# A change to a kernel

A Trainium2 kernel in Tile. Each change is traced through the code before it is run; then its result is given, and at the end why.

## The inputs

From the reference program:

~~~python
D_MODEL = 1024
BATCH = 1
SEQ = 512
DEPTH = 1
HEAD_DIM = 64
D_PLE = 256
A_WIDTH = D_MODEL // 2
A_HEADS = A_WIDTH // HEAD_DIM
MOBA_BLOCK = 256
MOBA_TOPK = 3
Q_BLOCK = 128
REL_BUCKETS = 32
REL_MAX_DIST = 128
B_WIDTH = D_MODEL // 4
POOL_WINDOWS = (2, 4, 8, 16)
B_GROUPS = len(POOL_WINDOWS)
B_GROUP = B_WIDTH // B_GROUPS
C_WIDTH = D_MODEL // 4
C_HEADS = C_WIDTH // HEAD_DIM
SGU_CHUNK = 128
D_MIX = A_WIDTH + B_WIDTH + C_WIDTH
IN_WIDTHS = (A_WIDTH,) * 4 + (B_WIDTH,) * 2 + (C_WIDTH,) * 3
D_IN = sum(IN_WIDTHS)
EPS = 1e-6
NEG = -1e30
kernel_name = "hybrid_moba_pool_sgu_trunk"
_drawn_inputs = setup_inputs
def setup_inputs(seed: int = 0) -> dict:
    key = jax.random.key(seed)
    ks = jax.random.split(key, 14)
    f32 = jnp.float32
    T = SGU_CHUNK
    return {
        'x': jax.random.normal(ks[0], (BATCH, SEQ, D_MODEL), f32),
        'p': jax.random.normal(ks[1], (DEPTH, BATCH, SEQ, D_PLE), f32),
        'norm_g': 1.0 + 0.1 * jax.random.normal(ks[2], (DEPTH, D_MODEL), f32),
        'w_in': jax.random.normal(ks[3], (DEPTH, D_MODEL, D_IN), f32) * D_MODEL ** -0.5,
        'w_out': jax.random.normal(ks[4], (DEPTH, D_MIX, D_MODEL), f32) * D_MIX ** -0.5,
        'rel_bias': 0.5 * jax.random.normal(ks[5], (REL_BUCKETS, A_HEADS), f32),
        'pool_w': jax.random.normal(ks[6], (DEPTH, B_GROUPS, B_GROUP, B_GROUP), f32) * B_GROUP ** -0.5,
        'pool_scale': 1.0 + 0.1 * jax.random.normal(ks[7], (DEPTH, B_WIDTH), f32),
        'sgu_w': jax.random.normal(ks[8], (DEPTH, C_HEADS, T, T), f32) * T ** -0.5,
        'sgu_b': 1.0 + 0.1 * jax.random.normal(ks[9], (DEPTH, C_HEADS, T), f32),
        'ple_w': jax.random.normal(ks[10], (DEPTH, D_PLE, D_MODEL), f32) * D_PLE ** -0.5,
        'ple_gate_w': jax.random.normal(ks[11], (DEPTH, D_MODEL, D_MODEL), f32) * D_MODEL ** -0.5,
        'final_g': 1.0 + 0.1 * jax.random.normal(ks[12], (D_MODEL,), f32),
    }
def setup_inputs(seed=0):
    import zlib
    import numpy as np
    out = dict(_drawn_inputs(seed))
    spreads = {}
    factors = {}
    for name, (base, spread) in spreads.items():
        noise = np.random.default_rng([zlib.crc32(name.encode()), seed]).standard_normal(out[name].shape)
        drawn = base * np.exp(spread * noise) if base else spread * noise
        out[name] = __import__('jax').numpy.asarray(drawn.astype(out[name].dtype))
    for name, factor in factors.items():
        out[name] = (out[name] * factor).astype(out[name].dtype)
    return out
~~~

## The kernel

This version passes the check below.

~~~python
import math
from contextlib import ExitStack
import numpy as np
import concourse.bass as bass
import concourse.tile as tile
from concourse import mybir
from concourse.masks import make_identity
from concourse._compat import with_exitstack
F32 = mybir.dt.float32
F32R = mybir.dt.float32r
BF16 = mybir.dt.bfloat16
AF = mybir.ActivationFunctionType
ALU = mybir.AluOpType
P = 128
S = 512
D = 1024
NT = S // P
KD = D // P
HEADS = 8
HD = 64
DP = 256
EPS = 1e-6
BIG = 1e30
WINDOWS = (2, 4, 8, 16)
TW = 640
ORDER = "q0 k0 q1 k1 b0 q2 k2 v0 q3 k3 u0 b1 u1 g6 g7 g4 g5 g0 g1 g2 g3"
UNIT = 5
WARM = 14
PM = 4
PB = 6
LAG = 4
HELD = 6
RATE = 1.6
SS_AT = 3
def bucket_ranges():
    n = np.arange(0, S)
    nf = np.maximum(n, 1).astype(np.float32)
    large = 16 + (np.log(nf / np.float32(16)) / np.float32(math.log(8.0)) * np.float32(16)).astype(np.int32)
    b = np.where(n < 16, n, np.minimum(large, 31))
    out = []
    for v in range(32):
        at = np.nonzero(b == v)[0]
        out.append((int(at[0]), int(at[-1])))
    return out
@with_exitstack
def trunk(ctx: ExitStack, tc: tile.TileContext, t: dict, out: bass.AP):
    nc = tc.nc
    pool = lambda name, **k: ctx.enter_context(tc.tile_pool(name=name, **k))
    const = pool("const", bufs=1)
    wp = pool("wp", bufs=3)
    big = pool("big", bufs=1)
    gen = pool("gen", bufs=21 - PB)
    small = pool("small", bufs=4)
    dram = pool("dram", bufs=1, space=bass.MemoryType.DRAM)
    pm = pool("pm", bufs=PM, space=bass.MemoryType.PSUM)
    pa = pool("pa", bufs=8 - PM, space=bass.MemoryType.PSUM)
    def f(ap):
        return ap.bitcast(F32)
    def bank(p, name):
        return p.tile([P, 512], F32, tag="mm" if p is pm else "at", name=name)
    def temp(name, dt=F32):
        return gen.tile([P, 512], dt, tag="t", name=name)
    def cut_into(hi, lo, raw):
        nc.scalar.activation(hi, raw, AF.Copy)
        nc.vector.tensor_tensor(lo, raw, f(hi), op=ALU.subtract)
    def three(ps, lh, ll, rh, rl, first, last):
        return [lambda: nc.tensor.matmul(ps, lh, rh, start=first, stop=False),
                lambda: nc.tensor.matmul(ps, lh, rl, start=False, stop=False),
                lambda: nc.tensor.matmul(ps, ll, rh, start=False, stop=last)]
    def go(mms, n=UNIT):
        for i, m in enumerate(mms):
            m()
            if i % n == n - 1:
                yield
    def run(mms):
        for m in mms:
            m()
    chunks = {"q": lambda m: [t["wq"][m]], "k": lambda m: [t["wk"][m]], "b": lambda m: [t["wxb"][m]], "u": lambda m: [t["wu"][m]],
              "v": lambda m: [t["wvc"][0], t["wvc"][1]], "g": lambda m: [t["wg"][m]]}
    order = [(z[0], int(z[1])) for z in ORDER.split()]
    gates = [m for z, m in order if z == "g"]
    stream = ([t["wv"][c] for c in range(4)] + [w for z, m in order for w in chunks[z](m)]
              + [t["wo"][m] for m in range(KD)] + [t["wpg"][e, c] for e in range(2) for c in range(4)])
    raws, parts, used = [], [], [0]
    def fetch(upto):
        while len(raws) < min(upto, len(stream)):
            raw = wp.tile([P, 1024], F32, tag="raw", name=f"raw_{len(raws)}")
            nc.sync.dma_start(raw, stream[len(raws)])
            raws.append(raw)
    last_parts, lows = [], []
    def flush():
        for z in lows:
            z()
        lows.clear()
    def low(hi, lo, raw):
        return lambda: nc.vector.tensor_tensor(lo, raw, f(hi), op=ALU.subtract)
    def cut(upto):
        while len(parts) < min(upto, len(stream)):
            j = len(parts)
            fetch(j + 1)
            if j >= len(stream) - 2:
                if not last_parts:
                    last_parts.extend(big.tile([P, 2, 1024], F32R, tag=n, name=f"last_{n}") for n in ("ph", "pl"))
                hi, lo = (z[:, j - len(stream) + 2, :] for z in last_parts)
            else:
                hi, lo = (wp.tile([P, 1024], F32R, tag=n, name=f"{n}_{j}") for n in ("hi", "lo"))
            nc.scalar.activation(hi, raws[j], AF.Copy)
            lows.append(low(hi, lo, raws[j]))
            parts.append((hi, lo))
    def take(n=1, ahead=3):
        j = used[0]
        used[0] += n
        flush()
        cut(max(j + n, j + ahead))
        if n > 1:
            flush()
        fetch(len(parts) + 3 - len(lows))
        return parts[j] if n == 1 else parts[j:j + n]
    zero = const.tile([P, 256], BF16, name="zero")
    nc.vector.memset(zero, 0.0)
    pl_raw = [wp.tile([P, 1024], F32, tag="raw", name=f"raw_{n}") for n in ("pT", "plw0", "plw1")]
    first = [slice(0, 256), slice(256, 512), slice(512, 1024)]
    for ks in first:
        nc.sync.dma_start(pl_raw[0][:, ks], t["pT"][:, ks])
        nc.sync.dma_start(pl_raw[1][:, ks], t["plw"][0][:, ks])
    nc.sync.dma_start(pl_raw[2], t["plw"][1])
    cols = const.tile([P, 10], F32, name="cols")
    nc.sync.dma_start(cols, t["cols"])
    relT = const.tile([HEADS, 32], F32, name="relT")
    nc.sync.dma_start(relT, t["relT"])
    xt = [big.tile([P, D], F32, tag="A", name=f"x_{j}", bufs=4) for j in range(4)]
    xk = [xt[k // 2][:, (k % 2) * 512:(k % 2 + 1) * 512] for k in range(KD)]
    for k in range(4):
        nc.sync.dma_start(xk[k], t["xT"][k])
    ident = const.tile([P, P], F32, name="ident")
    make_identity(nc, ident)
    flip = const.tile([P, P], F32, name="flip")
    nc.gpsimd.memset(flip, 0.0)
    nc.gpsimd.affine_select(flip, flip, pattern=[[1, P]], compare_op=ALU.not_equal, fill=1.0, base=-(P - 1), channel_multiplier=1)
    half = const.tile([P, 4], F32, name="half")
    nc.vector.memset(half, -0.5)
    ones = const.tile([P, 1], F32, name="ones")
    nc.vector.memset(ones, 1.0)
    warm = bank(pm, "ps_warm")
    for _ in range(WARM):
        nc.tensor.matmul(warm[:, :256], zero[:, :P], zero, start=True, stop=True)
    tab = big.tile([HEADS, TW], F32, tag="ph", name="tab")
    nc.gpsimd.memset(tab, BIG)
    neg = const.tile([HEADS, 32], F32, name="neg")
    nc.gpsimd.tensor_scalar(neg, relT, -1.0, None, op0=ALU.mult)
    for b, (lo_d, hi_d) in enumerate(bucket_ranges()):
        n = hi_d - lo_d + 1
        a = 511 - hi_d
        nc.gpsimd.tensor_copy(tab[:, a:a + n], neg[:, b:b + 1].to_broadcast([HEADS, n]))
    tab_d = dram.tile([HEADS, TW], F32, name="tab_d")
    hth = big.tile([P, KD, S], F32R, tag="acth", name="hn_hi")
    htl = big.tile([P, KD, S], F32R, tag="actl", name="hn_lo")
    def gain(k):
        nc.scalar.activation(hth[:, k, :], xk[k], AF.Copy, scale=cols[:, k:k + 1])
        nc.vector.scalar_tensor_tensor(htl[:, k, :], xk[k], cols[:, k:k + 1], f(hth[:, k, :]), op0=ALU.mult, op1=ALU.subtract)
    pth, ptl = (wp.tile([P, 1024], F32R, tag=n, name=f"{n}_pT") for n in ("hi", "lo"))
    wh0, wl0 = (wp.tile([P, 1024], F32R, tag=n, name=f"{n}_plw0") for n in ("hi", "lo"))
    wh1, wl1 = (wp.tile([P, 1024], F32R, tag=n, name=f"{n}_plw1") for n in ("hi", "lo"))
    ple = [big.tile([P, D], F32, tag="ple", name=f"ple_{i}", bufs=4) for i in range(NT)]
    def ple_mm(ps, i, k, wh, wl, a=0, b=512):
        c = slice(k * 512 + i * P, k * 512 + (i + 1) * P)
        ks = slice(k * 512 + a, k * 512 + b)
        run(three(ps[:, a:b], pth[:, c], ptl[:, c], wh[:, ks], wl[:, ks], k == 0 and a == 0, k == 1 and b == 512))
    ps0 = [bank(pa, f"ps_ple0{i}") for i in range(NT)]
    for ks in first:
        cut_into(pth[:, ks], ptl[:, ks], pl_raw[0][:, ks])
        cut_into(wh0[:, ks], wl0[:, ks], pl_raw[1][:, ks])
    for i, a in ((0, 0), (1, 0), (2, 0), (3, 0), (0, 256), (1, 256), (2, 256), (3, 256)):
        ple_mm(ps0[i], i, 0, wh0, wl0, a, a + 256)
    for i, a in ((0, 0), (0, 256), (1, 0), (1, 256), (2, 0), (2, 256), (3, 0), (3, 256)):
        ple_mm(ps0[i], i, 1, wh0, wl0, a, a + 256)
    fetch(1)
    for k in (4, 5):
        nc.sync.dma_start(xk[k], t["xT"][k])
    fetch(2)
    for k in (6, 7):
        nc.sync.dma_start(xk[k], t["xT"][k])
    cut_into(wh1, wl1, pl_raw[2])
    fetch(3)
    nc.sync.dma_start(tab_d, tab)
    gain(0)
    gain(1)
    for i in range(NT):
        nc.scalar.activation(ple[i][:, :512], ps0[i], AF.Copy)
        if i == 1:
            cut(1)
            flush()
    gain(2)
    gain(3)
    fetch(4)
    bias = []
    for h in range(HEADS):
        b_t = big.tile([P, 512], F32, tag="B", name=f"bias_{h}", bufs=8)
        nc.sync.dma_start(b_t, bass.AP(tensor=tab_d.tensor, offset=tab_d.offset + h * TW, ap=[[1, P], [1, 512]]))
        bias.append(b_t)
    for i in range(NT):
        ps = bank(pm, f"ps_ple1{i}")
        for k in range(2):
            ple_mm(ps, i, k, wh1, wl1)
        gain(4 + i)
        nc.vector.tensor_copy(ple[i][:, 512:], ps)
    rstd = const.tile([P, NT], F32, name="rstd")
    rbc = temp("rbc")
    sq_t = [temp(f"sq_{k}") for k in range(KD)]
    def square(k):
        nc.scalar.activation(sq_t[k], xk[k], AF.Square)
    def add_up(eng, a, b):
        eng.tensor_tensor(a, a, b, op=ALU.add)
    def row_scale():
        ps = bank(pm, "ps_ss")
        for i in range(NT):
            nc.tensor.matmul(ps[:, i:i + 1], sq_t[7][:, i * P:(i + 1) * P], ones, start=True, stop=True)
        ms = const.tile([P, NT], F32, name="ms")
        nc.vector.tensor_scalar(ms, ps[:, :NT], 1.0 / D, EPS, op0=ALU.mult, op1=ALU.add)
        nc.gpsimd.tensor_tensor(rstd, ms, half, op=ALU.pow)
    def row_scale_wide():
        ps = bank(pm, "ps_rbc")
        for i in range(NT):
            nc.tensor.matmul(ps[:, i * P:(i + 1) * P], rstd[:, i:i + 1].to_broadcast([P, P]), ident, start=True, stop=True)
        nc.scalar.activation(rbc, ps, AF.Copy)
    def rescale(k):
        hn = temp(f"hn_{k}")
        nc.vector.scalar_tensor_tensor(hn, xk[k], cols[:, k:k + 1], rbc, op0=ALU.mult, op1=ALU.mult)
        nc.scalar.activation(hth[:, k, :], hn, AF.Copy)
        return low(hth[:, k, :], htl[:, k, :], hn)
    def value(i):
        v_t = big.tile([P, D], F32R, tag="A", name=f"v_{i}", bufs=4)
        v4 = v_t.rearrange("p (m b c) -> p m b c", b=4, c=HD)
        src = vps[i].rearrange("p (m e c) -> p m e c", e=2, c=HD)
        nc.scalar.activation(v4[:, :, 0::3, :], src, AF.Copy, scale=rstd[:, i:i + 1])
        for e in range(2):
            nc.vector.scalar_tensor_tensor(v4[:, :, 1 + e, :], src[:, :, e, :], rstd[:, i:i + 1], f(v4[:, :, 3 * e, :]),
                                           op0=ALU.mult, op1=ALU.subtract)
        vst.append(v_t)
    vst = []
    vps = [bank(pa, f"ps_v{i}") for i in range(NT)]
    for k in range(KD):
        if k % 2 == 0:
            wh, wl = take(ahead=2)
            flush()
        if k == 0:
            for z in range(4):
                square(z)
            add_up(nc.gpsimd, sq_t[0], sq_t[1])
            add_up(nc.gpsimd, sq_t[0], sq_t[2])
        elif k == 1:
            square(4)
            square(5)
            add_up(nc.vector, sq_t[4], sq_t[3])
            add_up(nc.vector, sq_t[5], sq_t[4])
        elif k == 2:
            square(6)
            square(7)
            add_up(nc.vector, sq_t[6], sq_t[5])
            add_up(nc.vector, sq_t[7], sq_t[6])
            add_up(nc.vector, sq_t[7], sq_t[0])
        elif k >= 5:
            for z in ((0, 1, 2), (3,), (4, 5))[k - 5]:
                lows.append(rescale(z))
                if len(lows) > 1:
                    lows.pop(0)()
        kk = k % 2
        for i in range(NT):
            run(three(vps[i], hth[:, k, i * P:(i + 1) * P], htl[:, k, i * P:(i + 1) * P],
                      wh[:, kk * 512:(kk + 1) * 512], wl[:, kk * 512:(kk + 1) * 512], k == 0, k == KD - 1))
        if k == SS_AT:
            row_scale()
        if k == SS_AT + 1:
            row_scale_wide()
    for k in (6, 7):
        lows.append(rescale(k))
        lows.pop(0)()
    flush()
    sg_raw = temp("sg_raw")
    nc.sync.dma_start(sg_raw, t["sgT"])
    sgb = const.tile([P, 2, P], F32, name="sgb")
    for h in range(4):
        nc.sync.dma_start(sgb[(h % 2) * HD:(h % 2 + 1) * HD, h // 2, :],
                          bass.AP(tensor=t["sgb"].tensor, offset=t["sgb"].offset + h * P, ap=[[0, HD], [1, P]]))
    pw_raw = temp("pw_raw")[:, :256].rearrange("p (m q) -> p m q", m=2)
    nc.gpsimd.memset(pw_raw, 0.0)
    for g in range(4):
        r = slice((g % 2) * HD, (g % 2 + 1) * HD)
        nc.sync.dma_start(pw_raw[r, g // 2, r], t["pw"][g])
    inv = const.tile([P, 2], F32, name="inv")
    icnt = const.tile([P, 2, 16], F32, name="icnt")
    cnt = const.tile([P, 16], F32, name="cnt")
    nc.gpsimd.iota(cnt, pattern=[[1, 16]], base=1, channel_multiplier=0, allow_small_or_imprecise_dtypes=True)
    nc.gpsimd.affine_select(sg_raw.rearrange("p (h q) -> p h q", q=P), sg_raw.rearrange("p (h q) -> p h q", q=P),
                            pattern=[[0, 4], [1, P]], compare_op=ALU.is_ge, fill=0.0, base=0, channel_multiplier=-1)
    sgh = const.tile([P, 4 * P], F32R, name="sgh")
    sgl = const.tile([P, 4 * P], F32R, name="sgl")
    pwh = const.tile([P, 2, P], F32R, name="pwh")
    pwl = const.tile([P, 2, P], F32R, name="pwl")
    def prepare():
        cut_into(sgh, sgl, sg_raw)
        cut_into(pwh, pwl, pw_raw)
        for g, w in enumerate(WINDOWS):
            r = slice((g % 2) * HD, (g % 2 + 1) * HD)
            nc.vector.memset(inv[r, g // 2:g // 2 + 1], 1.0 / w)
            nc.vector.tensor_scalar(icnt[r, g // 2, :], cnt[r], float(w), None, op0=ALU.min)
        nc.vector.reciprocal(icnt, icnt)
    qk, probs, sums, score, heads, yat = {}, {}, {}, {}, {}, {}
    def project(name):
        wh, wl = take()
        ps = bank(pm, f"ps_{name}")
        mms = []
        for k in range(KD):
            w1, w2 = wh[:, k * P:(k + 1) * P], wl[:, k * P:(k + 1) * P]
            mms += three(ps, w1, w2, hth[:, k, :], htl[:, k, :], k == 0, k == KD - 1)
        return ps, mms
    side, progress = [], [0]
    def make_q(m):
        ps, mms = project(f"q{m}")
        yield from go(mms)
        b3 = lambda ap: ap.rearrange("p (i q) -> p i q", q=P)
        r = [slice(e * HD, (e + 1) * HD) for e in range(2)]
        def chain():
            while progress[0] < 2 * NT * (m - 1):
                yield
            st = [gen.tile([P, 512], F32R, tag="q", name=f"qs_{2 * m + e}", bufs=4) for e in range(2)]
            sc = -1.0 / math.sqrt(HD)
            for e in range(2):
                nc.scalar.activation(b3(st[e][r[e]]), b3(ps[r[e]])[:, :, ::-1], AF.Copy, scale=sc)
            yield
            for e in range(2):
                nc.vector.scalar_tensor_tensor(b3(st[e][r[1 - e]]), b3(ps[r[e]])[:, :, ::-1], sc, f(b3(st[e][r[e]])),
                                               op0=ALU.mult, op1=ALU.subtract)
            qk[m] = [[z] for z in st]
        side.append(chain())
    def make_k(m):
        ps, mms = project(f"k{m}")
        yield from go(mms)
        r = [slice(e * HD, (e + 1) * HD) for e in range(2)]
        def chain():
            while progress[0] < 2 * NT * (m - 1) or m not in qk:
                yield
            kl = gen.tile([P, 512], F32R, tag="kl", name=f"kl_{m}", bufs=2)
            kh = [gen.tile([P, 512], F32R, tag="kh", name=f"kh_{2 * m + e}", bufs=4) for e in range(2)]
            for e in range(2):
                for z in range(2):
                    nc.scalar.activation(kh[e][r[z]], ps[r[e]], AF.Copy)
            yield
            for e in range(2):
                nc.vector.tensor_tensor(kl[r[e]], ps[r[e]], f(kh[e][r[e]]), op=ALU.subtract)
                qk[m][e] += [kh[e], kl]
        side.append(chain())
    lim = 0.5 * BIG * 256.0 / math.sqrt(HD)
    def scores(h, i):
        qs, kh, kl = qk[h // 2][h % 2]
        r = slice((h % 2) * HD, (h % 2 + 1) * HD)
        n = P * (i + 1)
        nn = max(n, 256)
        ps = bank(pa, f"ps_s{h}{i}")
        iq = slice(i * P, (i + 1) * P)
        nc.tensor.matmul(ps[:, :nn], qs[:, iq], kh[:, :nn], start=True, stop=False)
        nc.tensor.matmul(ps[:, :nn], qs[r, iq], kl[r, :nn], start=False, stop=True)
        sc = gen.tile([P, 512], F32, tag="p", name=f"s_{h}{i}", bufs=PB)
        st = small.tile([P, 8], F32, tag="st", name=f"st_{h}{i}", bufs=8)
        probs[h, i], sums[h, i] = sc, st
        score[h, i] = ps
        if i >= 2:
            gs = gen.tile([P, 256], BF16, tag="gs", name=f"gs_{h}{i}", bufs=2)
            nc.scalar.activation(gs, ps[:, :256], AF.Copy, accum_out=st[:, 2:3])
    def lowest(h, i):
        n = P * (i + 1)
        sc, st, ps = probs[h, i], sums[h, i], score[h, i]
        b = bias[h][:, 512 - n:]
        if i < 2:
            nc.vector.tensor_tensor_reduce(sc[:, :n], ps[:, :n], b, 1.0, 3e38, ALU.add, ALU.min, st[:, 0:1])
        else:
            nc.vector.tensor_tensor_reduce(sc[:, :256], ps[:, :256], b[:, :256], 1.0, 3e38, ALU.add, ALU.min, st[:, 3:4])
            nc.vector.tensor_tensor_reduce(sc[:, 256:n], ps[:, 256:n], b[:, 256:], 1.0, 3e38, ALU.add, ALU.min, st[:, 4:5])
            nc.vector.tensor_scalar(st[:, 5:6], st[:, 2:3], lim, 1e38, op0=ALU.is_ge, op1=ALU.mult)
            nc.vector.scalar_tensor_tensor(st[:, 0:1], st[:, 3:4], st[:, 5:6], st[:, 4:5], op0=ALU.add, op1=ALU.min)
            nc.vector.tensor_tensor(st[:, 6:7], st[:, 0:1], st[:, 5:6], op=ALU.subtract)
    def powers(h, i):
        n = P * (i + 1)
        sc, st = probs[h, i], sums[h, i]
        if i < 2:
            nc.scalar.activation(sc[:, :n], sc[:, :n], AF.Exp, bias=st[:, 0:1], scale=-1.0, accum_out=st[:, 1:2])
        else:
            nc.scalar.activation(sc[:, :256], sc[:, :256], AF.Exp, bias=st[:, 6:7], scale=-1.0, accum_out=st[:, 1:2])
            nc.scalar.activation(sc[:, 256:n], sc[:, 256:n], AF.Exp, bias=st[:, 0:1], scale=-1.0, accum_out=st[:, 7:8])
    def normalise(h, i):
        n = P * (i + 1)
        sc, st = probs[h, i], sums[h, i]
        if i >= 2:
            nc.vector.tensor_tensor(st[:, 1:2], st[:, 1:2], st[:, 7:8], op=ALU.add)
        nc.vector.reciprocal(st[:, 2:3], st[:, 1:2])
        nc.vector.tensor_scalar(sc[:, :n], sc[:, :n], st[:, 2:3], None, op0=ALU.mult)
    def turn(h, i):
        if i == 0:
            heads[h] = [big.tile([P, NT, 512], F32R, tag=n, name=f"{n}_{h}") for n in ("ph", "pl")]
            for z in heads[h]:
                nc.gpsimd.memset(f(z[:, 3, 256:384]), 0.0)
        ph, pl = heads[h]
        n = i + 1
        ps = bank(pa, f"ps_t{h}{i}")
        for j in range(n):
            nc.tensor.transpose(ps[:, j * P:(j + 1) * P], probs[h, i][:, j * P:(j + 1) * P], flip)
        src = ps[:, :n * P].rearrange("p (j q) -> p j q", q=P)
        iq = slice(i * P, (i + 1) * P)
        nc.scalar.activation(ph[:, :n, iq], src, AF.Copy)
        return low(ph[:, :n, iq], pl[:, :n, iq], src)
    def weigh(h):
        ph, pl = heads[h]
        m, e = h // 2, h % 2
        if e == 0:
            yat[m] = temp(f"y_{m}")
        y = yat[m]
        ps = bank(pa, f"ps_o{h}")
        for j in range(NT):
            a = P * min(j, 2)
            lv = vst[j][:, h * P:(h + 1) * P]
            nc.tensor.matmul(ps[:, a:], lv, ph[:, j, a:], start=(j == 0), stop=False)
            nc.tensor.matmul(ps[:, a:], lv, pl[:, j, a:], start=False, stop=(j == NT - 1))
        r = slice(e * HD, (e + 1) * HD)
        o = slice((1 - e) * HD, (2 - e) * HD)
        nc.scalar.activation(y[r], ps[o], AF.Copy)
        return lambda: nc.vector.tensor_tensor(y[r], ps[r], y[r], op=ALU.add)
    def attention():
        tiles = [(h, i) for h in range(HEADS) for i in range(NT)]
        at = lambda d: tiles[d] if 0 <= d < len(tiles) else None
        add = None
        for s in range(len(tiles) + LAG + 2):
            while at(s) and len(qk.get(at(s)[0] // 2, [()])[0]) < 3:
                yield
            part = turn(*at(s - LAG)) if at(s - LAG) else None
            if add:
                add()
                add = None
            yield
            if at(s - LAG - 1) and (s - LAG) % NT == 0:
                add = weigh(at(s - LAG - 1)[0])
            if at(s):
                scores(*at(s))
            if at(s - 1):
                normalise(*at(s - 1))
            if part:
                part()
            if at(s):
                lowest(*at(s))
            yield
            if at(s):
                powers(*at(s))
            progress[0] = s + 1
            yield
    vn, mixed = {}, {}
    def make_vn():
        w = take(2)
        for i in range(NT):
            ps = bank(pm, f"ps_vc{i}")[:, :256]
            mms = []
            for k in range(KD):
                wh, wl = w[k // 4]
                c = slice((k % 4) * 256, (k % 4 + 1) * 256)
                mms += three(ps, hth[:, k, i * P:(i + 1) * P], htl[:, k, i * P:(i + 1) * P], wh[:, c], wl[:, c], k == 0, k == KD - 1)
            yield from go(mms, 2 * UNIT)
            def chain(i=i, ps=ps):
                bs = small.tile([P, 6], F32, tag="bs", name=f"bs_{i}")
                mv = small.tile([P, 4], F32, tag="mv", name=f"mv_{i}")
                nc.vector.bn_stats(bs, ps)
                nc.vector.bn_aggr(mv[:, :2], bs)
                nc.gpsimd.tensor_scalar(mv[:, 2:3], mv[:, 1:2], EPS, None, op0=ALU.add)
                nc.gpsimd.tensor_tensor(mv[:, 3:4], mv[:, 2:3], half[:, :1], op=ALU.pow)
                yield
                yield
                v = temp(f"vn_{i}")[:, :256]
                nc.vector.tensor_scalar(v, ps, mv[:, 0:1], mv[:, 3:4], op0=ALU.subtract, op1=ALU.mult)
                vs = temp(f"vns_{i}", F32R)
                nc.scalar.activation(vs[:, :256], v, AF.Copy)
                yield
                low(vs[:, :256], vs[:, 256:], v)()
                vn[i] = (vs[:, :256], vs[:, 256:])
            side.append(chain())
    def mix(m):
        y = temp(f"y_{6 + m}")
        for half_ in range(2):
            ps = bank(pm, f"ps_sg{m}{half_}")
            for a in range(2):
                vh, vl = vn[2 * half_ + a]
                c = slice(m * P, (m + 1) * P)
                w = slice(m * 256, (m + 1) * 256)
                run(three(ps[:, a * 256:(a + 1) * 256], vh[:, c], vl[:, c], sgh[:, w], sgl[:, w], True, True))
            p4 = ps.rearrange("p (a e q) -> p a e q", a=2, e=2)
            for e in range(2):
                r = slice(e * HD, (e + 1) * HD)
                nc.vector.tensor_tensor(
                    y[r, half_ * 256:(half_ + 1) * 256].rearrange("p (a q) -> p a q", a=2), p4[r, :, e, :],
                    sgb[r, m:m + 1, :].to_broadcast([HD, 2, P]), op=ALU.add)
            yield
            yield
        mixed[m] = y
    def make_u(m):
        ps, mms = project(f"u{m}")
        yield from go(mms)
        def chain():
            while m not in mixed:
                yield
            yat[6 + m] = mixed[m]
            nc.vector.tensor_tensor(yat[6 + m], ps, yat[6 + m], op=ALU.mult)
        side.append(chain())
    def pooling(m):
        ps, mms = project(f"xb{m}")
        yield from go(mms)
        def chain():
            a = temp(f"pool_x{m}")
            nc.scalar.activation(a, ps, AF.Copy)
            two = [temp(f"pool_s{m}{z}") for z in range(2)]
            w_lo, w_hi = WINDOWS[2 * m], WINDOWS[2 * m + 1]
            step, src, dst = 1, a, 0
            while 2 * step <= w_hi:
                r = slice(0, P) if 2 * step <= w_lo else slice(HD, P)
                d = two[dst]
                nc.vector.tensor_tensor(d[r, step:], src[r, step:], src[r, :512 - step], op=ALU.add)
                nc.vector.tensor_copy(d[r, :step], src[r, :step])
                if 2 * step > w_lo:
                    nc.scalar.activation(d[:HD], src[:HD], AF.Copy)
                yield
                src, dst, step = d, 1 - dst, 2 * step
            pf = two[dst]
            nc.vector.scalar_tensor_tensor(pf[:, 16:], src[:, 16:], inv[:, m:m + 1], a[:, 16:], op0=ALU.mult, op1=ALU.subtract)
            nc.vector.tensor_tensor(pf[:, :16], src[:, :16], icnt[:, m, :], op=ALU.mult)
            nc.vector.tensor_tensor(pf[:, :16], pf[:, :16], a[:, :16], op=ALU.subtract)
            yield
            ph, pl = temp(f"pooled_h{m}", F32R), temp(f"pooled_l{m}", F32R)
            nc.scalar.activation(ph, pf, AF.Copy)
            yield
            low(ph, pl, pf)()
            yield
            yield
            yield
            ps2 = bank(pm, f"ps_pool{m}")
            run(three(ps2, pwh[:, m, :], pwl[:, m, :], ph, pl, True, True))
            y = temp(f"y_{4 + m}")
            nc.scalar.activation(y, ps2, AF.Copy, scale=cols[:, 8 + m:9 + m])
            yat[4 + m] = y
        side.append(chain())
    yh, yl = {}, {}
    y4, held, busy, credit = [], [], [], [0]
    def gate(c):
        ps, mms = project(f"g{c}")
        yield from go(mms)
        def chain():
            sg = temp(f"sg_{c}")
            if len(yh) + len(held) < HELD:
                held.append(c)
                nc.scalar.activation(sg, ps, AF.Copy)
                while busy:
                    yield
                for _ in range(gates.index(c)):
                    yield
                nc.scalar.activation(sg, sg, AF.Silu)
            else:
                while busy:
                    yield
                nc.scalar.activation(sg, ps, AF.Silu)
            while c not in yat:
                yield
            yield
            nc.vector.tensor_tensor(sg, sg, yat[c], op=ALU.mult)
            if c >= 4:
                hi, lo = (big.tile([P, 512], F32R, tag="B", name=f"y{n}_{c}", bufs=8) for n in "hl")
            else:
                if not y4:
                    y4.extend(big.tile([P, NT, 512], F32R, tag=n, name=f"y4{n}") for n in ("ph", "pl"))
                hi, lo = y4[0][:, c, :], y4[1][:, c, :]
            nc.scalar.activation(hi, sg, AF.Copy)
            yield
            low(hi, lo, sg)()
            yh[c], yl[c] = hi, lo
        side.append(chain())
    def tick():
        flush()
        for g in list(side):
            try:
                next(g)
            except StopIteration:
                side.remove(g)
        credit[0] = credit[0] + RATE if busy else 0
        while busy and credit[0] >= 1:
            credit[0] -= 1
            try:
                next(busy[0])
            except StopIteration:
                busy.clear()
    def through(g):
        for _ in g:
            tick()
    def mixes():
        while len(vn) < NT:
            yield
        for m in range(2):
            yield from mix(m)
    def vn_and_mix(m):
        side.append(mixes())
        yield from make_vn()
    make = {"q": make_q, "k": make_k, "b": pooling, "u": make_u, "v": vn_and_mix, "g": gate}
    for z, m in order:
        through(make[z](m))
        if z == "q" and m == 0:
            prepare()
            for i in range(NT):
                value(i)
            busy.append(attention())
    ht = []
    for j in range(4):
        h_t = big.tile([P, D], F32, tag="A", name=f"h_{j}", bufs=4)
        for z in range(2):
            nc.sync.dma_start(h_t[:, z * 512:(z + 1) * 512], t["xT"][2 * j + z])
            ht.append(h_t[:, z * 512:(z + 1) * 512])
    h2h = big.tile([P, KD, S], F32R, tag="acth", name="h_hi")
    h2l = big.tile([P, KD, S], F32R, tag="actl", name="h_lo")
    def part(m, ps, w, span):
        for c in span:
            cs = slice(c * P, (c + 1) * P)
            run(three(ps, w[0][:, cs], w[1][:, cs], yh[c], yl[c], c == gates[0], c == gates[-1]))
    def residual(m, ps):
        nc.vector.tensor_tensor(ht[m], ps, ht[m], op=ALU.add)
        cut_into(h2h[:, m, :], h2l[:, m, :], ht[m])
    w = take(2)
    ps = [bank(pm, f"ps_h{m}") for m in range(2)]
    for m in range(2):
        while any(c not in yh for c in gates[:-1]):
            tick()
        part(m, ps[m], w[m], gates[:-1])
        while side or busy:
            tick()
    for m in range(2):
        part(m, ps[m], w[m], gates[-1:])
        residual(m, ps[m])
    for m in range(2, KD):
        w = take()
        ps = bank(pm, f"ps_h{m}")
        part(m, ps, w, gates)
        flush()
        residual(m, ps)
    h2 = {(i, e): big.tile([P, 512], F32, tag="B", name=f"h2_{i}{e}", bufs=8) for e in range(2) for i in range(NT)}
    sq = const.tile([P, 4 * NT], F32, name="sq")
    def rows(i, e):
        tp = bank(pm, f"ps_hr{i}{e}")
        for k in range(4):
            nc.tensor.transpose(tp[:, k * P:(k + 1) * P], ht[4 * e + k][:, i * P:(i + 1) * P], ident)
        nc.scalar.activation(h2[i, e], tp, AF.Copy)
    added = {}
    def gated(i, c0, n, ps, dst, acc):
        g = temp(f"gate_{i}{c0}")[:, :n]
        nc.scalar.activation(g, ps, AF.Sigmoid)
        yield
        nc.vector.tensor_tensor(g, g, ple[i][:, c0:c0 + n], op=ALU.mult)
        added[i, c0] = nc.vector.tensor_tensor(dst, g, dst, op=ALU.add)
        yield
        junk = gen.tile([P, 512], BF16, tag="junk", name=f"fsq_{i}{c0}", bufs=2)
        nc.scalar.activation(junk[:, :n], dst, AF.Square, accum_out=acc)
    def norm(i, n):
        v1 = small.tile([P, 2], F32, tag="fv", name=f"fv_{i}")
        nc.vector.scalar_tensor_tensor(v1[:, 0:1], sq[:, 4 * i:4 * i + 1], D * EPS, sq[:, 4 * i + n:4 * i + n + 1], op0=ALU.add, op1=ALU.add)
        nc.gpsimd.tensor_tensor(v1[:, 1:2], v1[:, 0:1], half[:, :1], op=ALU.pow)
        return v1[:, 1:2]
    ps = [bank(pa, f"ps_g0{i}") for i in range(NT)]
    for c in range(4):
        wh, wl = take()
        for k in (2 * c, 2 * c + 1):
            z = slice((k % 2) * 512, (k % 2 + 1) * 512)
            for i in range(NT):
                run(three(ps[i], h2h[:, k, i * P:(i + 1) * P], h2l[:, k, i * P:(i + 1) * P], wh[:, z], wl[:, z], k == 0, k == KD - 1))
        flush()
        for n in (2 * c, 2 * c + 1):
            if n < 2 * NT - 1:
                rows(n % NT, n // NT)
    fg = wp.tile([P, D], F32, tag="raw", name="fg")
    nc.sync.dma_start(fg, bass.AP(tensor=t["fg"].tensor, offset=t["fg"].offset, ap=[[0, P], [1, D]]))
    nc.gpsimd.tensor_scalar(fg, fg, math.sqrt(D), None, op0=ALU.mult)
    w = take(4)
    for i in range(NT):
        side.append(gated(i, 0, 512, ps[i], h2[i, 0], sq[:, 4 * i:4 * i + 1]))
    def second(i, a, b, n):
        ps = bank(pa, f"ps_g1{i}{n}")[:, :b - a]
        mms = []
        for k in range(KD):
            wh, wl = w[k // 2]
            z = slice((k % 2) * 512 + a, (k % 2) * 512 + b)
            mms += three(ps, h2h[:, k, i * P:(i + 1) * P], h2l[:, k, i * P:(i + 1) * P], wh[:, z], wl[:, z], k == 0, k == KD - 1)
        yield from go(mms)
        return ps
    def finish(i, ps):
        yield from gated(i, 512, 512, ps, h2[i, 1], sq[:, 4 * i + 1:4 * i + 2])
        r = norm(i, 1)
        while (i + 1, 512) not in added:
            yield
        with tc.issue_after(added[i + 1, 512].ins):
            for e in range(2):
                es = slice(e * 512, (e + 1) * 512)
                nc.vector.scalar_tensor_tensor(h2[i, e], h2[i, e], r, fg[:, es], op0=ALU.mult, op1=ALU.mult)
                nc.sync.dma_start(out[i * P:(i + 1) * P, es], h2[i, e])
    def ticking(g):
        while True:
            try:
                next(g)
            except StopIteration as z:
                return z.value
            tick()
    for i in range(NT - 1):
        ps = ticking(second(i, 0, 512, 0))
        side.append(finish(i, ps))
    i = NT - 1
    nc.gpsimd.tensor_tensor(h2[i, 0], h2[i, 0], fg[:, :512], op=ALU.mult)
    a, b = h2[i, 1][:, :256], h2[i, 1][:, 256:]
    ps = ticking(second(i, 0, 256, 0))
    tp = bank(pm, "ps_hr_last")
    def turn_back(ks):
        for k in ks:
            nc.tensor.transpose(tp[:, k * P:(k + 1) * P], ht[4 + k][:, i * P:(i + 1) * P], ident)
    def first_half():
        g = temp("gate_last0")[:, :256]
        nc.scalar.activation(g, ps, AF.Sigmoid)
        yield
        nc.vector.tensor_tensor(g, g, ple[i][:, 512:768], op=ALU.mult)
        added[i, 512] = nc.vector.tensor_tensor(a, g, tp[:, :256], op=ALU.add)
        yield
        junk = gen.tile([P, 512], BF16, tag="junk", name="fsq_last0", bufs=2)
        nc.scalar.activation(junk[:, :256], a, AF.Square, accum_out=sq[:, 4 * i + 1:4 * i + 2])
        nc.gpsimd.tensor_tensor(a, a, fg[:, 512:768], op=ALU.mult)
        yield
        nc.vector.scalar_tensor_tensor(sq[:, 4 * i:4 * i + 1], sq[:, 4 * i:4 * i + 1], D * EPS, sq[:, 4 * i + 1:4 * i + 2],
                                       op0=ALU.add, op1=ALU.add)
    turn_back((0, 1))
    side.append(first_half())
    ps2 = ticking(second(i, 256, 512, 1))
    turn_back((2, 3))
    while side:
        tick()
    g = temp("gate_last1")[:, :256]
    nc.scalar.activation(g, ps2, AF.Sigmoid)
    nc.vector.tensor_tensor(g, g, ple[i][:, 768:], op=ALU.mult)
    nc.vector.tensor_tensor(b, g, tp[:, 256:], op=ALU.add)
    v1 = small.tile([P, 2], F32, tag="fv", name="fv_last")
    nc.vector.tensor_tensor_reduce(g, b, b, 1.0, 0.0, ALU.mult, ALU.add, sq[:, 4 * i + 2:4 * i + 3])
    nc.vector.tensor_tensor(v1[:, 0:1], sq[:, 4 * i:4 * i + 1], sq[:, 4 * i + 2:4 * i + 3], op=ALU.add)
    nc.gpsimd.tensor_tensor(v1[:, 1:2], v1[:, 0:1], half[:, :1], op=ALU.pow)
    r = v1[:, 1:2]
    rs = slice(i * P, (i + 1) * P)
    nc.vector.tensor_tensor(b, b, fg[:, 768:], op=ALU.mult)
    nc.scalar.activation(h2[i, 0][:, :256], h2[i, 0][:, :256], AF.Copy, scale=r)
    nc.vector.tensor_scalar(h2[i, 0][:, 256:], h2[i, 0][:, 256:], r, None, op0=ALU.mult)
    nc.vector.tensor_scalar(h2[i, 1], h2[i, 1], r, None, op0=ALU.mult)
    nc.scalar.dma_start(out[rs, :512], h2[i, 0])
    nc.sync.dma_start(out[rs, 512:], h2[i, 1])
def _layout(i):
    a = {k: np.asarray(v) for k, v in i.items()}
    def rows(w, c0, c1, kk):
        k = w.shape[0] // P
        v = w[:, c0:c1].reshape(k // kk, kk, P, c1 - c0)
        return v.transpose(0, 2, 1, 3).reshape(k // kk, P, kk * (c1 - c0))
    w = a["w_in"][0]
    col = lambda c: rows(w, c, c + P, KD)[0]
    o = {
        "xT": a["x"][0].T.reshape(KD, P, S),
        "pT": a["p"][0, 0].T.reshape(2, P, S).transpose(1, 0, 2).reshape(P, 2 * S),
        "plw": np.stack([rows(a["ple_w"][0], e * 512, (e + 1) * 512, 2)[0] for e in range(2)]),
        "wq": np.stack([col(m * P) for m in range(4)]),
        "wk": np.stack([col(512 + m * P) for m in range(4)]),
        "wv": rows(w, 1024, 1536, 2),
        "wg": np.stack([col(c) for c in (1536, 1664, 1792, 1920, 2304, 2432, 3072, 3200)]),
        "wxb": np.stack([col(2048 + m * P) for m in range(2)]),
        "wu": np.stack([col(2560 + m * P) for m in range(2)]),
        "wvc": rows(w, 2816, 3072, 4),
        "wo": np.stack([rows(a["w_out"][0], m * P, (m + 1) * P, KD)[0] for m in range(KD)]),
        "wpg": np.stack([rows(a["ple_gate_w"][0], e * 512, (e + 1) * 512, 2) for e in range(2)]),
        "relT": a["rel_bias"].T,
        "cols": np.concatenate([a["norm_g"][0].reshape(KD, P).T, a["pool_scale"][0].reshape(2, P).T], axis=1),
        "sgT": a["sgu_w"][0].transpose(2, 0, 1).reshape(P, 4 * P),
        "sgb": a["sgu_b"][0],
        "pw": a["pool_w"][0],
        "fg": a["final_g"],
    }
    return {k: np.ascontiguousarray(v) for k, v in o.items()}
def kernel(**inputs):
    import concourse.bacc as _bacc
    from concourse.bass_utils import run_bass_kernel_spmd as _run
    nc = _bacc.Bacc("TRN2", target_bir_lowering=False, num_devices=1)
    arrays, args = {}, {}
    for name, a in _layout(inputs).items():
        arrays[f"in_{name}"] = a
        args[name] = nc.dram_tensor(f"in_{name}", a.shape, mybir.dt.from_np(a.dtype), kind="ExternalInput").ap()
    out = nc.dram_tensor("out_h", (S, D), F32, kind="ExternalOutput").ap()
    with tile.TileContext(nc) as tc:
        trunk(tc, args, out)
    r = _run(nc, [arrays], core_ids=[0])
    return np.asarray(r.results[0]["out_h"]).reshape(1, S, D)
~~~

## The check

Each version is built for the chip and then run in the instruction-level simulator with its race detector on. The run must end, and the outputs must be finite and agree with the reference within bounds. A version can fail by a data race, a semaphore race, a deadlock, NaN or inf, wrong values, a read of memory that it has not written, or a refusal by the build. The simulator fills memory that was never written with NaN and refuses most reads of bytes that still belong to an earlier tile. Tile gives a tile its slot at its first write; tiles of one tag take their slots in the order in which the code first writes them, while other ready work may be reordered; a deadlock over slots is found when the kernel is built. The race detector takes semaphore waits and drains, with what follows from them, as order. Queue order serves between TensorE's matmuls and transposes, except in the row-tile case below; on another engine it does not order a compute instruction's write after an earlier compute instruction's read, whatever the distance. It also counts as data races, when nothing orders them, two engines on one PSUM bank and 32-partition quadrant, reads included; two matmuls from different row tiles of one tiling mode into one bank and quadrant; and two Pool instructions in which different Q7 cores both read or both write the same 16 partitions, the cores being counted from each operand's start partition. A wait on an engine's compute instruction covers its earlier compute instructions. Most reads of SBUF or PSUM bytes last written under another tensor's name are refused, padding included.

## Change 1, to the kernel above

~~~diff
--- before.py
+++ after.py
@@ -31,7 +31,7 @@
 LAG = 4
 HELD = 6
 RATE = 1.6
-SS_AT = 3
+SS_AT = 4
 def bucket_ranges():
     n = np.arange(0, S)
     nf = np.maximum(n, 1).astype(np.float32)
~~~

### Trace

1. The diff has one hunk. `SS_AT` goes from 3 to 4. It is read only in the value loop, `for k in range(KD)`, at `if k == SS_AT: row_scale()` and `if k == SS_AT + 1: row_scale_wide()`. Touched through these: PSUM tag "mm" (`ps_ss`, `ps_rbc`), `const` tiles `ms` and `rstd`, and the tag "t" tile `rbc`. No shape, pool size or index changes.

2. Places of the two calls within a trip. The body of trip k runs in this order: `take` on even k, then the `if k == 0 ... elif k >= 5` chain, then the twelve matmuls (four row blocks of three), then the two `SS_AT` tests at the bottom. Before the change `row_scale()` was traced at the bottom of k=3 and `row_scale_wide()` at the bottom of k=4. After it they come at the bottom of k=4 and k=5.

3. Does `row_scale()` still have its inputs? It reads `sq_t[7]` and `ones`. The squares are finished in trip k=2: `square(6)`, `square(7)`, then `add_up(nc.vector, sq_t[7], sq_t[6])`, `add_up(nc.vector, sq_t[7], sq_t[0])`. The bottom of k=4 is later than that, and nothing in trips 3 and 4 writes `sq_t[7]`. Its `rstd` is produced by `nc.gpsimd.tensor_tensor(rstd, ms, half, op=ALU.pow)` at the bottom of k=4. The input side is closed by the k=2 lines.

4. Does `row_scale_wide()` have its inputs? It reads `rstd`, now written at the bottom of k=4, and `ident`, made early by `make_identity(nc, ident)`. It writes four 128-column strips of `ps_rbc`, that is all 512 columns, then `nc.scalar.activation(rbc, ps, AF.Copy)`. That is legal and ordered by Tile's dependencies. Now this happens at the bottom of k=5.

5. Who reads `rbc`, and when? `rescale(k)` contains `nc.vector.scalar_tensor_tensor(hn, xk[k], cols[:, k:k + 1], rbc, op0=ALU.mult, op1=ALU.mult)`. Its calls come from `elif k >= 5: for z in ((0, 1, 2), (3,), (4, 5))[k - 5]`, so trip 5 calls `rescale(0)`, `rescale(1)`, `rescale(2)`, trip 6 calls `rescale(3)`, trip 7 calls `rescale(4)` and `rescale(5)`, and 6 and 7 follow the loop.

6. By hand for trip 5: no `take` (k odd); `rescale(0)` traces a VectorE read of all 512 columns of `rbc`; `rescale(1)` and `rescale(2)` do the same; then matmuls of k=5; then `row_scale_wide()`, the first and only write of `rbc`. Under the old value the write stood at the bottom of trip 4, one trip before these reads. Trips 6 and 7 still read after the write. Only the three reads of trip 5 are ahead of it.

7. Could another line write `rbc` before trip 5? `rbc = temp("rbc")` only names a [128, 512] F32 tile of tag "t"; it fills nothing. The only other uses of the name are the activation in `row_scale_wide` and the operand in `rescale`. No memset exists for it.

8. Could the scheduler put the write ahead of the reads? Dependencies follow the traced order: the read comes first, so the later write becomes a write after a read and must wait for the reads. Tile's reordering of ready work therefore cannot repair it. Semaphores order the accesses, but in the wrong direction, so this is not a race either.

9. What the read meets: `rbc` has no slot until its first write, which is the activation at the bottom of trip 5. At `rescale(0)` there are no bytes under that tile's name with written content. If an address is bound anyway, the bytes are either never written (NaN-filled) or under another tile's name. If the read is stopped earlier, it is stopped for being a read of an unwritten tile. How the builder words a read of a tile without a slot is not printed.

10. Other places: `lows` handling in trip 5 is unchanged, and PSUM "mm" with four buffers takes `ps_ss` and `ps_rbc` in the same sequence as before. `value(i)` reads `rstd` after the loop, well after its write.

11. Weighing: the read of `rbc` by `rescale(0)` before its only writer is certain on every schedule. A build-time refusal or stall for the slotless tile is a smaller possibility, as are NaN values reported downstream. The forecast is a failure by a read of memory that was never written.

Verdict before the run: it reads memory that it has not written, or goes out of bounds (chance of passing: 2 in 100).

### Result

The version read memory that it had not written, or went out of bounds.

~~~text
RuntimeError: Attempt to read data for sbuf tensor rbc_332 (id: 49) accessed memory that's uninitialized
~~~

## Trying a fix

Steps 5 to 9 already found this fault: `rbc_332` in the message is the tile `rbc`, read by `rescale(0)` in trip 5 before `row_scale_wide()` first writes it at the bottom of that trip. The repair must start the rescales in trip 6 and keep `SS_AT = 4`.

~~~diff
--- before.py
+++ after.py
@@ -260,6 +260,6 @@
             add_up(nc.vector, sq_t[7], sq_t[6])
             add_up(nc.vector, sq_t[7], sq_t[0])
-        elif k >= 5:
-            for z in ((0, 1, 2), (3,), (4, 5))[k - 5]:
+        elif k >= SS_AT + 2:
+            for z in ((0, 1, 2, 3), (4, 5))[k - SS_AT - 2]:
                 lows.append(rescale(z))
                 if len(lows) > 1:
~~~

Trip 6 now reads `rbc` after its write in trip 5. Chunks 0 to 3 are rescaled in trip 6, 4 and 5 in trip 7, each after the value matmuls on its chunk. `lows` carries the subtraction of chunk 3 into trip 7 and ends with that of chunk 5, as before. Tag "t" has the order of first writes of the kernel before change 1, `rbc` ahead of `hn_0`, and no tile is added. The remaining risk is an effect of the denser trip 6 on scheduling, which looks small. Chance of passing: 95 in 100.

The patched version passed the check.

The run confirms that starting the rescales in trip 6 cures the fault in the simulator; the patched version was not run on a chip. `SS_AT = 4` stays. Given up is the place of `rescale(0)` to `rescale(2)` ahead of trip 5's matmuls. The cause's "must start the rescales in trip 6" is too strong: by the code, `row_scale_wide()` traced ahead of trip 5's reads would also order them. No other place needs mending.

## Why change 1 failed

The rule is that a value has to be traced as written before it is read; it comes from the code's order and the check's refusal of unwritten memory. `SS_AT = 3` protected the kernel before the change, with the write one trip ahead of the first reads.

By the code a chip would be harmed too (not run): blocks 0 to 2 of `hth` and `htl` would be scaled by leftover bytes, and the later projections read them.

The trace in hindsight. Steps 5 and 6 decided it and hold, by placing the reads of trip 5 above the write at the bottom of the same trip. Step 9 left open whether a tile read before its first write stops the build; the result shows the read itself refused as uninitialized, and the verdict did not rest on the build's treatment.

To carry over. When a constant moves a producer call to a later loop trip, find the first trip that reads the product and compare places inside that trip: a call at the bottom comes after reads at the top.
